# A change to a kernel

A Trainium2 kernel in Tile. Each change is traced through the code before it is run; then its result is given, and at the end why.

## The inputs

From the reference program:

~~~python
D_MODEL = 1024
BATCH = 1
SEQ = 512
DEPTH = 1
CTX_LEN = 256
GRID_W = 64
D_CONV = D_MODEL
CONV_WIDTH = 3
GLA_HEADS = 4
GLA_DK = D_MODEL // (2 * GLA_HEADS)
GLA_DV = D_MODEL // GLA_HEADS
GLA_RANK = 16
GLA_TAU = 16.0
GLA_CHUNK = 64
QK_DIM = GLA_HEADS * GLA_DK
V_DIM = GLA_HEADS * GLA_DV
D_FF = 4 * D_MODEL
N_MOD = 6
RMS_EPS = 1e-6
IN_SPLITS = (D_CONV, D_CONV, D_CONV, QK_DIM, QK_DIM, V_DIM, V_DIM, GLA_RANK, GLA_RANK, D_MODEL, D_MODEL)
N_IN = sum(IN_SPLITS)
kernel_name = "hybrid_shortconv_gla_prefix_dit_block"
_drawn_inputs = setup_inputs
def setup_inputs(seed: int = 0) -> dict:
    key = jax.random.key(seed)
    ks = jax.random.split(key, 24)
    nrm = jax.random.normal
    f32 = jnp.float32
    d = D_MODEL
    return {
        "x": nrm(ks[0], (BATCH, SEQ, d), f32),
        "c": nrm(ks[1], (BATCH, d), f32),
        "ctx": nrm(ks[2], (BATCH, CTX_LEN, d), f32),
        "c_ctx": nrm(ks[3], (d,), f32),
        "w_ada": nrm(ks[4], (DEPTH, d, N_MOD * d), f32) * (0.5 * d ** -0.5),
        "b_ada": nrm(ks[5], (DEPTH, N_MOD * d), f32) * 0.01,
        "g_norm1": 1.0 + 0.01 * nrm(ks[6], (DEPTH, d), f32),
        "w_in": nrm(ks[7], (DEPTH, d, N_IN), f32) * d ** -0.5,
        "b_in": nrm(ks[8], (DEPTH, N_IN), f32) * 0.01,
        "conv_w": nrm(ks[9], (DEPTH, CONV_WIDTH, D_CONV), f32) * CONV_WIDTH ** -0.5,
        "w_conv_out": nrm(ks[10], (DEPTH, D_CONV, d), f32) * D_CONV ** -0.5,
        "w_a2_f": nrm(ks[11], (DEPTH, GLA_RANK, QK_DIM), f32) * GLA_RANK ** -0.5,
        "b_a_f": 1.0 + 0.1 * nrm(ks[12], (DEPTH, QK_DIM), f32),
        "w_a2_b": nrm(ks[13], (DEPTH, GLA_RANK, QK_DIM), f32) * GLA_RANK ** -0.5,
        "b_a_b": 1.0 + 0.1 * nrm(ks[14], (DEPTH, QK_DIM), f32),
        "g_gla_norm": 1.0 + 0.01 * nrm(ks[15], (DEPTH, V_DIM), f32),
        "w_gla_out": nrm(ks[16], (DEPTH, V_DIM, d), f32) * V_DIM ** -0.5,
        "w_o": nrm(ks[17], (DEPTH, d, d), f32) * d ** -0.5,
        "g_norm2": 1.0 + 0.01 * nrm(ks[18], (DEPTH, d), f32),
        "w_up": nrm(ks[19], (DEPTH, d, D_FF), f32) * d ** -0.5,
        "w_down": nrm(ks[20], (DEPTH, D_FF, d), f32) * D_FF ** -0.5,
        "g_final": 1.0 + 0.01 * nrm(ks[21], (d,), f32),
    }
def setup_inputs(seed=0):
    import zlib
    import numpy as np
    out = dict(_drawn_inputs(seed))
    spreads = {}
    factors = {'ctx': 17.419,
     'c_ctx': 25.816,
     'b_ada': 3.232,
     'g_norm1': 21.391,
     'b_in': 23.159,
     'w_a2_f': 5.052,
     'b_a_f': 200.0,
     'w_a2_b': 3.294,
     'b_a_b': 179.631,
     'g_gla_norm': 200.0,
     'g_norm2': 200.0,
     'g_final': 158.323}
    for name, (base, spread) in spreads.items():
        noise = np.random.default_rng([zlib.crc32(name.encode()), seed]).standard_normal(out[name].shape)
        drawn = base * np.exp(spread * noise) if base else spread * noise
        out[name] = __import__('jax').numpy.asarray(drawn.astype(out[name].dtype))
    for name, factor in factors.items():
        out[name] = (out[name] * factor).astype(out[name].dtype)
    return out
~~~

## The kernel

This version passes the check below. Parts that the changes do not touch are left out, as marked.

~~~python
from contextlib import ExitStack
import concourse.bass as bass
import concourse.tile as tile
from concourse import mybir
from concourse._compat import with_exitstack
from concourse.masks import make_identity
F32 = mybir.dt.float32
F32R = mybir.dt.float32r
BF16 = mybir.dt.bfloat16
I32 = mybir.dt.int32
AF = mybir.ActivationFunctionType
ALU = mybir.AluOpType
P = 128
HP = P // 2
D = 1024
SEQ = 512
CTX = 256
KT = D // P
MT = SEQ // P
MC = CTX // P
HEADS = 4
DK = 128
DV = 256
RANK = 16
TAU = 16.0
EPS = 1e-6
GRID_W = 64
D_FF = 4 * D
NFF = D_FF // P
LEVELS = 7
C_XA, C_B, C_C, C_Q, C_K, C_V, C_R = 0, 1024, 2048, 3072, 3584, 4096, 5120
# ... lines 32 to 39 stand in the diff
    es: ExitStack,
    tc: tile.TileContext,
    x, c, ctx, c_ctx, w_ada, b_ada, g_norm1, w_in, b_in, conv_w, w_conv_out,
    w_a2_f, b_a_f, w_a2_b, b_a_b, g_gla_norm, w_gla_out, w_o, g_norm2,
    w_up, w_down, g_final, out,
):
    nc = tc.nc
    x, ctx, w_ada, w_in = x[0], ctx[0], w_ada[0], w_in[0]
    conv_w, w_conv_out, w_gla_out, w_o = conv_w[0], w_conv_out[0], w_gla_out[0], w_o[0]
# ... lines 49 to 57 stand in the diff
            self.engine = engine
        def __getattr__(self, name):
            op = getattr(self.engine, name)
            def traced(*args, **kwargs):
                ins = op(*args, **kwargs)
                if Engine.ordered:
                    tc.keep_in_program_order(ins)
                return ins
            return traced
# ... lines 67 to 74 stand in the diff
    def raw_tile(name):
        return wp.tile([P, 1024], F32, tag="raw", name=name, bufs=NRAW)
    def pinned(ins):
        tc.keep_in_program_order(ins)
    def split(src, hi, lo):
        act.copy(out=hi, in_=src)
        dve.tensor_tensor(out=lo, in0=src, in1=hi.bitcast(F32), op=ALU.subtract)
    def parts_of(name, src):
        got = blk(name + "h", F32R), blk(name + "l", F32R)
        split(src, *got)
        return got
    def weights(name, src):
        raw = raw_tile("r_" + name)
        a, b = src.shape[1], src.shape[2]
        nc.sync.dma_start(out=raw.rearrange("p (a b) -> p a b", a=a), in_=src)
        hi = wp.tile([P, 1024], F32R, tag="hi", name="h_" + name)
# ... lines 91 to 96 stand in the diff
            pe.matmul(ps, l, r, start=False, stop=stop and r is (rl if late else rh))
    def cols(w, c0, n=P):
        return w[:, c0:c0 + n].rearrange("(k p) c -> p k c", p=P)
    def rows(w, k0, c0):
        return w[k0 * P:(k0 + 2) * P, c0:c0 + 512].rearrange("(k p) c -> p k c", p=P)
    def rstd(name, ss, n):
        w = ss.shape[1]
        v = sp.tile([P, w], F32, tag="rs_v", name="v_" + name)
        y = sp.tile([P, w], F32, tag="rs_y", name="y_" + name)
        t = sp.tile([P, w], F32, tag="rs_t", name="t_" + name)
        dve.tensor_scalar(out=v, in0=ss, scalar1=1.0 / n, scalar2=EPS, op0=ALU.mult, op1=ALU.add)
# ... lines 108 to 111 left out
        dve.tensor_scalar(out=t, in0=t, scalar1=-0.5, scalar2=1.5, op0=ALU.mult, op1=ALU.add)
        dve.tensor_tensor(out=y, in0=y, in1=t, op=ALU.mult)
        return y
    def rstd_col(name, first, last, n):
        b, v, y, t = (sp.tile([P, 1], F32, tag="rc_" + i, name=f"{i}_{name}") for i in "bvyt")
        dve.tensor_scalar(out=b, in0=first, scalar1=1.0 / n, scalar2=EPS, op0=ALU.mult, op1=ALU.add)
        act.activation(out=t, in_=last, func=AF.Ln, scale=1.0 / n, bias=b)
        act.activation(out=y, in_=t, func=AF.Exp, scale=-0.5)
        dve.scalar_tensor_tensor(out=v, in0=last, scalar=1.0 / n, in1=b, op0=ALU.mult, op1=ALU.add)
        dve.scalar_tensor_tensor(out=t, in0=y, scalar=y, in1=v, op0=ALU.mult, op1=ALU.mult)
        dve.tensor_scalar(out=t, in0=t, scalar1=-0.5, scalar2=1.5, op0=ALU.mult, op1=ALU.add)
        return y, t
# ... lines 124 to 131 stand in the diff
    def ada_raw(k, q):
        raw = raw_tile(f"wa_{k}_{q}")
        for g in range(2):
            c0 = g * D + k * P
            nc.sync.dma_start(out=raw.rearrange("p (k g m) -> p k g m", k=KT // 2, g=2)[:, :, g, :],
                              in_=w_ada[q * 512:(q + 1) * 512, c0:c0 + P].rearrange("(k p) c -> p k c", p=P))
        return raw
# ... lines 139 to 150 stand in the diff
        return wr
# ... lines 152 to 165 stand in the diff
    vec(nc.gpsimd, vec_a, 16, b_ada)
    vec(nc.gpsimd, vec_a, 64, g_norm1[0])
    vec(nc.gpsimd, vec_a, 72, g_norm2[0])
    vec(nc.gpsimd, vec_a, 80, g_gla_norm[0])
    vec(nc.gpsimd, vec_b, 0, b_in[0:C_LRF])
    vec(nc.gpsimd, vec_b, 48, b_in[C_GA:])
    nc.gpsimd.dma_start(out=vec_b[64:88, :], in_=conv_w.rearrange("t (r q) -> (t r) q", q=P))
    vec(nc.gpsimd, vec_b, 88, b_a_f[0])
    vec(nc.gpsimd, vec_b, 92, b_a_b[0])
    for s, (c0, w) in enumerate(((C_LRF, w_a2_f), (C_LRB, w_a2_b))):
        for i in range(3):
            r0 = 64 * s + 16 * i
            nc.gpsimd.dma_start(out=vec_b[96:97, r0:r0 + 16], in_=b_in[c0:c0 + RANK].unsqueeze(0))
            nc.gpsimd.dma_start(out=a2[r0:r0 + 16, :], in_=w[0])
    nc.sync.dma_start(out=lr_raw, in_=cols(w_in, C_LRF, 2 * RANK))
    col_a = const.tile([P, 88], F32, name="col_a")
    col_b = const.tile([P, 97], F32, name="col_b")
    def ca(i):
        return col_a[:, i:i + 1]
# ... lines 185 to 191 stand in the diff
            dve.scalar_tensor_tensor(out=junk, in0=src, scalar=1.0, in1=src, op0=ALU.mult, op1=ALU.mult, accum_out=dst)
    def scaled(eng, dst, src, scale):
        if eng is act:
            return act.activation(out=dst, in_=src, func=AF.Copy, scale=scale)
        else:
            return dve.tensor_scalar(out=dst, in0=src, scalar1=scale, scalar2=None, op0=ALU.mult)
    def token_sums(toks, ss, m):
        for hf in range(2):
            sum_sq(ss[:, m, hf:hf + 1], toks[m][hf], (act, dve)[hf])
    def token_rstd(name, ss):
        tot = sp.tile([P, ss.shape[1]], F32, tag="rs_s", name="s_" + name)
        dve.tensor_tensor(out=tot, in0=ss[:, :, 0], in1=ss[:, :, 1], op=ALU.add)
        return rstd(name, tot, D)
    def normalized(toks, r, hf, c0=0, c1=512):
# ... lines 206 to 212 left out
    def low_rank_products(ps, h, k0):
        for k in range(k0, k0 + 4):
            g = slice(32 * (k - k0), 32 * (k - k0) + 32)
            pe.matmul(ps[g], lr_raw[:, k, :], h[k], start=k0 == 0, stop=k0 > 0)
    def low_rank_parts(ps, n):
        parts = blk("lrp")[:, 0:n]
        act.copy(out=parts, in_=ps)
        return parts
    def low_rank_sum(parts, n):
        ps = psum("ps_lrs")[:, 0:n]
        pe.matmul(ps, lr_sel, parts, start=True, stop=True)
        return ps
    def constants():
        ps = psum("ps_vb")
        pe.transpose(out=ps[:, 0:97], in_=vec_b, identity=ident[:97, :97])
        dve.tensor_copy(out=col_b, in_=ps[:, 0:97])
        a2h, a2l = blk("a2h", F32R), blk("a2l")
        act.copy(out=a2h, in_=a2)
# ... lines 231 to 238 stand in the diff
    m_01 = const.tile([P, 1], F32, name="m_01")
    m_1, m_2 = row_m[:, 1:2], row_m[:, 2:3]
    a2s = blk("a2s", F32R)
    mod = const.tile([P, KT, 2, 2], F32, name="mod")
    c_hi, c_lo, c_f32, h_f32, wk = [], [], [], [], []
    _, h_hi = big("hh")
    _, h_lo = big("hl")
    def key_weights(k):
        wr = key_raws.pop(k)
        wk.append((blk(f"wkh_{k}", F32R), blk(f"wkl_{k}", F32R)))
        split(wr, *wk[k])
    def mod_products(k):
        psm = psum("ps_mod")
        for kk in range(KT):
            g = slice(32 * (kk % 4), 32 * (kk % 4) + 32)
            w = mod_w[k][kk // 4].rearrange("p (k n) -> p k n", k=KT // 2)
            pe.matmul(psm[g, 0:256], silu_w[:, kk, :], w[:, kk % 4, :], start=kk < 4, stop=kk >= 4)
# ... lines 256 to 262 stand in the diff
        psm = psum("ps_mc")
        for g in range(2):
            pe.matmul(psm[:, 2 * g:2 * g + 2], sm[:, g * P:(g + 1) * P], sel[:, 0:2], start=True, stop=True)
        dve.tensor_scalar(out=mod[:, k, 0, :], in0=psm[:, 0:2], scalar1=ca(16 + k), scalar2=None, op0=ALU.add)
        dve.tensor_scalar(out=mod[:, k, 1, :], in0=psm[:, 2:4], scalar1=ca(24 + k), scalar2=ca(64 + k), op0=ALU.add, op1=ALU.mult)
    def transposed(name, toks, k):
        pst = psum(name)
# ... lines 270 to 272 left out
    def latent_h(k, pst=None):
        pst = pst or transposed("ps_xt", x_tok, k)
        h_f32.append(blk("h_f32"))
        modulated(pst, h_hi[k], h_lo[k], h_f32[k], mod[:, k, 1, 0:1], mod[:, k, 0, 0:1])
    Engine.ordered = True
    dve.tensor_scalar(out=par, in0=par, scalar1=HP - 1, scalar2=None, op0=ALU.bitwise_and)
    dve.tensor_tensor(out=lev, in0=lev, in1=par, op=ALU.bitwise_xor)
    for l in range(LEVELS - 1):
        dve.tensor_scalar(out=masks[:, l, :], in0=lev, scalar1=1 << l, scalar2=None, op0=ALU.is_ge)
    for l in range(LEVELS - 2):
        dve.tensor_tensor(out=masks[:, l, :], in0=masks[:, l, :], in1=masks[:, l + 1, :], op=ALU.subtract)
    dve.tensor_tensor(out=ident2, in0=ident[:, 0:HP], in1=ident[:, HP:P], op=ALU.add)
    dve.tensor_scalar(out=ident2, in0=ident2, scalar1=2.0, scalar2=None, op0=ALU.mult)
    act.copy(out=ones_r, in_=ones)
    tmp_g = const.tile([P, 2, 4], F32, name="tmp_g")
    dve.tensor_reduce(out=tmp_g, in_=ident.rearrange("p (s g r) -> p s g r", s=2, g=4), axis=mybir.AxisListType.X, op=ALU.add)
    dve.tensor_tensor(out=row_m, in0=tmp_g[:, 0, 0:3], in1=tmp_g[:, 1, 0:3], op=ALU.add)
    dve.tensor_tensor(out=m_02, in0=row_m[:, 0:1], in1=row_m[:, 2:3], op=ALU.add)
# ... lines 291 to 297 stand in the diff
                        in_=sel[:, 16 * s:16 * s + 16].unsqueeze(1).to_broadcast([P, 3, RANK]))
    ps = psum("ps_c")
    pe.transpose(out=ps[:, 0:16], in_=vec_a[0:16, :], identity=ident[:16, :16])
    silu_c = const.tile([P, KT, 2], F32, name="silu_c")
    act.activation(out=silu_c, in_=ps[:, 0:16].rearrange("p (s k) -> p k s", s=2), func=AF.Silu)
    dve.tensor_copy(out=silu_w[:, :, 0:2], in_=silu_c)
    mod_w = {0: wa_first}
    pinned(nc.scalar.preload_act_table_set(TABLES))
    ss_x = const.tile([P, MT, 2], F32, name="ss_x")
    for m in range(MT):
        token_sums(x_tok, ss_x, m)
        if m == 2:
            ps = psum("ps_va")
            pe.transpose(out=ps[:, 0:88], in_=vec_a, identity=ident[:88, :88])
# ... lines 312 to 316 left out
    sm = mod_rows(0, psm)
# ... lines 318 to 333 left out
    for k in range(KT):
# ... lines 335 to 351 left out
        for h in range(HEADS):
            if h == 0 and k + 1 < KT:
                sm = mod_rows(k + 1)
            if h == 2 and k + 1 < KT:
                with tc.high_priority(offset=60):
                    mod_cols(k + 1, sm)
                    latent_h(k + 1)
            mm3(ps_k[h], wk[k][0][:, h * P:(h + 1) * P], wk[k][1][:, h * P:(h + 1) * P], h_hi[k], h_lo[k], st, sp_, st)
        mm3(ps_q0, wq[0][:, k, :], wq[1][:, k, :], h_hi[k], h_lo[k], st, sp_)
    class Stream:
        def __init__(self, plan, ahead):
            self.plan, self.ahead = plan, ahead
            self.done, self.used, self.live, self.ready = 0, 0, 0, {}
# ... lines 365 to 371 stand in the diff
            self.used += 1
            self.pump()
            got, w = self.ready.pop(self.used - 1)
            assert got == name, (got, name)
            return w
        def free(self):
            self.live -= 1
            self.pump()
    plan = [("v", rows(w_in, 2 * g, C_V + 512 * hf)) for hf in range(2) for g in range(KT // 2)]
    plan.append(("q", cols(w_in, C_Q + DK)))
    for j in range(KT):
        plan += [("xa", cols(w_in, C_XA + j * P)), ("c", cols(w_in, C_C + j * P)), ("b", cols(w_in, C_B + j * P))]
        if j in (1, 4):
            plan.append(("q", cols(w_in, C_Q + (2 if j == 1 else 3) * DK)))
# ... lines 386 to 393 stand in the diff
        act.activation(out=hi, in_=ps, func=AF.Identity, bias=cb(96))
        dve.tensor_scalar(out=full, in0=ps, scalar1=cb(96), scalar2=None, op0=ALU.add)
        dve.tensor_tensor(out=full, in0=full, in1=hi.bitcast(F32), op=ALU.subtract)
        dve.tensor_scalar(out=full, in0=full, scalar1=m_1, scalar2=None, op0=ALU.mult)
        dve.scalar_tensor_tensor(out=st, in0=hi.bitcast(F32), scalar=m_02, in1=full, op0=ALU.mult, op1=ALU.add)
        return st
    def log_decay(name, st, h, s, dst):
        n = dst.shape[1]
        ps = psum("ps_g" + name)[:, 0:n]
# ... lines 403 to 411 left out
    v_lat = [[None, None] for _ in range(MT)]
    v_ctx = [[None, None] for _ in range(MC)]
    lr_lat = low_rank("l", low_rank_sum(lr_parts, SEQ), SEQ)
    q_t[0] = blk("q_0")
    dve.tensor_scalar(out=q_t[0], in0=ps_q0, scalar1=cb(24), scalar2=float(DK) ** -0.5, op0=ALU.add, op1=ALU.mult)
    for h in range(HEADS):
        k_lat.append(blk(f"k_{h}"))
        act.activation(out=k_lat[h], in_=ps_k[h], func=AF.Identity, bias=cb(28 + h))
    ss_c = const.tile([P, MC, 2], F32, name="ss_c")
    for m in range(MC):
        token_sums(c_tok, ss_c, m)
    r_c = token_rstd("c", ss_c)
    for hf in range(2):
        normalized(c_tok, r_c, hf)
# ... lines 426 to 433 stand in the diff
        s0[h] = blk(f"s0_{h}")
        ls = [blk("cls")[:, 0:CTX] for _ in range(2)]
        w = [blk("cw")[:, 0:CTX] for _ in range(2)]
        for s in range(2):
            log_decay("c", lr_ctx[0], h, s, ls[s])
        dve.memset(w[0][:, CTX - 1:CTX], 0.0)
        dve.memset(w[1][:, 0:1], 0.0)
        yield
        dve.tensor_tensor_scan(out=w[0][:, 0:CTX - 1][:, ::-1], data0=ls[0][:, 1:CTX][:, ::-1],
                                     data1=zero[:, 0:CTX - 1], initial=0.0, op0=ALU.add, op1=ALU.add)
        dve.tensor_tensor_scan(out=w[1][:, 1:CTX], data0=ls[1][:, 0:CTX - 1],
                                     data1=zero[:, 0:CTX - 1], initial=0.0, op0=ALU.add, op1=ALU.add)
# ... lines 446 to 449 left out
        ps = psum("ps_kwt")
# ... lines 451 to 457 left out
        ps = psum("ps_s0")
# ... lines 459 to 462 left out
        act.copy(out=s0[h], in_=ps)
    def scores(name, k, q, off):
        ps = psum(name)[:, 0:MT * HP].rearrange("p (c t) -> p c t", c=MT)
# ... lines 466 to 470 left out
    def values_of(name, vt, h):
        got = []
        for m in range(len(vt)):
            if m % 2 == 0:
                hi, lo = blk(name + "h", F32R), blk(name + "l", F32R)
            ms = slice((m % 2) * DV, (m % 2 + 1) * DV)
# ... lines 477 to 481 left out
    def attention(h):
# ... lines 483 to 497 left out
        ps = scores("ps_sd", kk, q, 0)
# ... lines 499 to 554 left out
        for _ in cst:
# ... lines 556 to 563 left out
        for i in range(MT - 1):
            prev, sb = sb, blk("st")
            ps = psum("ps_st")
            for s in range(2):
                m = orders[s][i]
                cs = slice(s * DV, (s + 1) * DV)
# ... lines 570 to 580 left out
        for m in (1, 2, 0, 3):
            ps = psum("ps_o")[:, 0:DV]
            ms = slice(m * P, (m + 1) * P)
            mm3(ps, *(t[:, ms] for t in sc_p), *vl[m], True, False)
            mm3(ps, *(t[:, ms] for t in lpf_p), *st_p[0][m], False, False)
            mm3(ps, *(t[:, ms] for t in lrb_p), *st_p[1][m], False, True)
            dve.tensor_copy(out=v_of(o_tok, m, h), in_=ps)
            sum_sq(ss[:, m:m + 1], ps, act)
# ... lines 589 to 591 left out
        r = rstd("o", ss, DV)
        for m in range(MT):
            scaled(act, v_of(o_tok, m, h), v_of(o_tok, m, h), r[:, m:m + 1])
        heads_done.append(h)
# ... lines 596 to 602 stand in the diff
            nc.gpsimd.memset(acc[hf], 0.0)
            nc.gpsimd.dma_start(out=acc[hf][0:1, :], in_=b_ada[c0:c0 + 512].unsqueeze(0))
        for k in range(KT):
            wa = raw_tile("wa")
            nc.sync.dma_start(out=wa, in_=w_ada[k * P:(k + 1) * P, i * D:(i + 1) * D])
            for hf in range(2):
                dve.scalar_tensor_tensor(out=acc[hf], in0=wa[:, hf * 512:(hf + 1) * 512], scalar=silu_c[:, k, 0:1],
                                               in1=acc[hf], op0=ALU.mult, op1=ALU.add)
            yield
# ... lines 612 to 618 stand in the diff
        for hf in range(2):
            ps = psum("ps_ar")
            pe.matmul(ps, ones_r, parts[hf][0], start=True, stop=False)
            pe.matmul(ps, ones_r, parts[hf][1], start=False, stop=True)
            act.copy(out=acc[hf], in_=ps)
# ... lines 624 to 627 left out
    sh2 = const.tile([P, KT], F32, name="sh2")
    def second_mods():
        yield from ada_sum(3)
        ps = psum("ps_ac")
        for k in range(KT):
            pe.matmul(ps[:, k:k + 1], ada[3][k // 4][:, (k % 4) * P:(k % 4 + 1) * P], ones[:, 0:1], start=True, stop=True)
# ... lines 634 to 636 left out
        for hf in range(2):
            g2 = blk("g2")
            nc.gpsimd.dma_start(out=g2, in_=g_norm2[0][hf * 512:(hf + 1) * 512].partition_broadcast(P))
            dve.scalar_tensor_tensor(out=ada[4][hf], in0=ada[4][hf], scalar=1.0, in1=g2, op0=ALU.add, op1=ALU.mult)
        yield from ada_rows(2)
    def tiles(name, act, wt):
        ps = psum("ps_" + name)
        for k in range(KT):
            mm3(ps, wt[0][:, k, :], wt[1][:, k, :], act[k][0], act[k][1], k == 0, k == KT - 1)
        return ps
    h_lat = list(zip(h_hi, h_lo))
    def project(name, act=None):
        wt = ws.take(name)
        ps = tiles(name, act or h_lat, wt)
        ws.free()
        return ps
    def context_h():
# ... lines 654 to 660 stand in the diff
            c_f32.append(bf[:, o:o + CTX])
            modulated(pst[:, 0:CTX], c_hi[k], c_lo[k], c_f32[k], mod[:, k, 1, 1:2], mod[:, k, 0, 1:2])
    ya, gate, gb, og = [], [], [], []
    def projections():
        for hf in range(2):
            vb = blk(f"vb_{hf}")
            nc.gpsimd.dma_start(out=vb, in_=b_in[C_V + 512 * hf:C_V + 512 * hf + 512].partition_broadcast(P))
            wv = [ws.take("v") for _ in range(KT // 2)]
            for m in range(MT + MC):
                if hf == 0 and m == 2:
                    context_h()
                if hf == 0 and m == MT:
                    ps = psum("ps_lrc")[:, 0:CTX]
# ... lines 674 to 676 left out
                    for h in range(HEADS):
                        ps = psum("ps_kc")[:, 0:CTX]
                        for k in range(KT):
                            mm3(ps, wk[k][0][:, h * P:(h + 1) * P], wk[k][1][:, h * P:(h + 1) * P], c_hi[k], c_lo[k], k == 0, k == KT - 1)
                        if h % 2 == 0:
                            kb = blk(f"kc_{h}")
                        k_ctx.append(kb[:, CTX * (h % 2):CTX * (h % 2) + CTX])
                        act.activation(out=k_ctx[h], in_=ps, func=AF.Identity, bias=cb(28 + h))
                        if h == 0:
                            lr_ctx.append(low_rank("c", low_rank_sum(lr_parts_c, CTX), CTX))
                        if h % 2 == 0:
                            yield
                ps = psum("ps_v")
                for k in range(KT):
                    hh, hl = (h_hi[k], h_lo[k]) if m < MT else (c_hi[k], c_lo[k])
                    ms = slice((m % MT) * P, (m % MT + 1) * P)
# ... lines 693 to 699 stand in the diff
        def query(h):
            ps = project("q")
            q_t[h] = blk(f"q_{h}")
            dve.tensor_scalar(out=q_t[h], in0=ps, scalar1=cb(24 + h), scalar2=float(DK) ** -0.5, op0=ALU.add, op1=ALU.mult)
        query(1)
        yield
        for j in range(KT):
            xa = blk("xa")
            ps = project("xa")
            act.activation(out=xa, in_=ps, func=AF.Identity, bias=cb(j))
            yield
            ps = project("c")
            dve.scalar_tensor_tensor(out=xa, in0=ps, scalar=cb(16 + j), in1=xa, op0=ALU.add, op1=ALU.mult)
            t = blk("cv")
            act.activation(out=t, in_=xa, func=AF.Copy, scale=cb(64 + 8 + j))
            u3 = xa.rearrange("p (r w) -> p r w", w=GRID_W)
            t3 = t.rearrange("p (r w) -> p r w", w=GRID_W)
            dve.scalar_tensor_tensor(out=t3[:, :, 1:], in0=u3[:, :, :-1], scalar=cb(64 + j), in1=t3[:, :, 1:], op0=ALU.mult, op1=ALU.add)
            dve.scalar_tensor_tensor(out=t3[:, :, :-1], in0=u3[:, :, 1:], scalar=cb(80 + j), in1=t3[:, :, :-1], op0=ALU.mult, op1=ALU.add)
            yield
            ps = project("b")
            dve.scalar_tensor_tensor(out=t, in0=ps, scalar=cb(8 + j), in1=t, op0=ALU.add, op1=ALU.mult)
            ya.append((blk(f"yah_{j}", F32R), blk(f"yal_{j}", F32R)))
            split(t, *ya[j])
            yield
            if j in (1, 4):
                query(2 if j == 1 else 3)
                yield
        for j in range(KT):
            ps = project("ga")
            gate.append(blk("ga"))
# ... lines 731 to 735 left out
        for j in range(KT):
            ps = project("co", ya)
            dve.tensor_tensor(out=gate[j], in0=gate[j], in1=ps, op=ALU.mult)
            yield
    def gates():
        for j in range(KT):
            ps = project("r")
            rg = blk("rg")
            pinned(act.activation(out=rg, in_=ps, func=AF.Silu, bias=cb(40 + j)))
            pst = transposed("ps_ot", o_tok, j)
            dve.scalar_tensor_tensor(out=rg, in0=pst, scalar=ca(80 + j), in1=rg, op0=ALU.mult, op1=ALU.mult)
            og.append((blk(f"ogh_{j}", F32R), blk(f"ogl_{j}", F32R)))
            split(rg, *og[j])
            yield
        for j in range(KT):
            ps = project("gb")
            gb.append(blk("gb"))
            pinned(act.activation(out=gb[j], in_=ps, func=AF.Sigmoid, bias=cb(56 + j)))
            yield
        pinned(nc.scalar.preload_act_table_set(TABLES))
    att, mods = all_attention(), second_mods()
    for i, _ in enumerate(projections()):
        next(att, None)
        if i >= MODS_FROM:
            next(mods, None)
    for _ in att:
        next(mods, None)
    for _ in gates():
        next(mods, None)
    for _ in mods:
        pass
    y = []
    for j in range(KT):
        ps = project("go", og)
        dve.tensor_tensor(out=gb[j], in0=gb[j], in1=ps, op=ALU.mult)
        dve.tensor_tensor(out=gb[j], in0=gate[j], in1=gb[j], op=ALU.add)
        y.append((blk(f"yh_{j}", F32R), blk(f"yl_{j}", F32R)))
        split(gb[j], *y[j])
    x1 = [[None, None] for _ in range(MT)]
    xr = [[None, None] for _ in range(MT)]
    ss2 = const.tile([P, MT, 2], F32, name="ss2")
    for hf in range(2):
        for m in range(MT):
# ... lines 779 to 785 stand in the diff
        x1[m][hf] = t
    ps_y = [psum("ps_y") for _ in range(MT)]
    for g in range(KT // 2):
        wt = ws.take("wo")
        for i in range(2):
            k = 2 * g + i
            for m in range(MT):
                ms = slice(m * P, (m + 1) * P)
                mm3(ps_y[m], y[k][0][:, ms], y[k][1][:, ms], wt[0][:, i, :], wt[1][:, i, :], k == 0, k == KT - 1)
        ws.free()
    _, h2_hi = big("h2h")
    _, h2_lo = big("h2l")
    wo1 = [ws.take("wo") for _ in range(KT // 2)]
    def second_half(m):
        ms = slice(m * P, (m + 1) * P)
        ps = psum("ps_y")
# ... lines 802 to 805 left out
        with tc.high_priority(offset=150):
            residual1(m, 1, ps)
            y_, t_ = rstd_col("n2", ss2[:, m, 0:1], ss2[:, m, 1:2], D)
            dve.tensor_tensor(out=y_, in0=y_, in1=t_, op=ALU.mult)
            xn = []
            for hf in range(2):
                xn.append(blk("xn"))
                dve.scalar_tensor_tensor(out=xn[hf], in0=x1[m][hf], scalar=y_, in1=ada[4][hf], op0=ALU.mult, op1=ALU.mult)
        return xn
    def second_h(m, xn):
        ms = slice(m * P, (m + 1) * P)
        for hf in range(2):
            ps = psum("ps_h2")
            for i in range(4):
                pe.transpose(out=ps[:, i * P:(i + 1) * P], in_=xn[hf][:, i * P:(i + 1) * P], identity=ident)
            for i in range(4):
                k = 4 * hf + i
                hi, lo, bias = h2_hi[k][:, ms], h2_lo[k][:, ms], sh2[:, k:k + 1]
# ... lines 824 to 839 stand in the diff
                residual1(i, 0, ps_y[i])
        xn = second_half(m)
        if m:
            second_h(m - 1, prev)
        prev = xn
    for f in range(EARLY):
# ... lines 846 to 922 stand in the diff
def kernel(**inputs):
    import numpy as _np
    import concourse.bacc as _bacc
# ... lines 926 to 930 left out
    for name in _INS:
        a = _np.ascontiguousarray(inputs[name])
        arrays[f"in_{name}_dram"] = a
        args.append(nc.dram_tensor(f"in_{name}_dram", a.shape, _mybir.dt.from_np(a.dtype), kind="ExternalInput").ap())
    for i, (shape, dtype) in enumerate(_OUTS):
        dt = _mybir.dt.from_np(_np.dtype(dtype))
        args.append(nc.dram_tensor(f"out_{i}_dram", shape, dt, kind="ExternalOutput").ap())
# ... lines 938 to 940 left out
    got = tuple(r.results[0][f"out_{i}_dram"] for i in range(len(_OUTS)))
    return got[0]
~~~

## The check

Each version is built for the chip and then run in the instruction-level simulator with its race detector on. The run must end, and the outputs must be finite and agree with the reference within bounds. A version can fail by a data race, a semaphore race, a deadlock, NaN or inf, wrong values, a read of memory that it has not written, or a refusal by the build. The simulator fills memory that was never written with NaN and refuses most reads of bytes that still belong to an earlier tile. Tile gives a tile its slot at its first write; tiles of one tag take their slots in the order in which the code first writes them, while other ready work may be reordered; a deadlock over slots is found when the kernel is built.

## Change 1, to the kernel above

~~~diff
--- before.py
+++ after.py
@@ -32,8 +32,10 @@
 C_LRF, C_LRB, C_GA, C_GB = 6144, 6160, 6176, 7200
 NRAW = 4
 NW = 5
-NBLK = 52
+NBLK = 35
+NKEEP = 16
 MODS_FROM = 44
+UP_ORDER = [16 * j + 4 * g + i for g in range(4) for j in range(2) for i in range(4)]
 TABLES = "natural_log_exp_and_others"
 @with_exitstack
 def hybrid_block_kernel(
@@ -49,9 +51,10 @@
     w_up, w_down, b_in, b_ada, out = w_up[0], w_down[0], b_in[0], b_ada[0], out[0]
     const = es.enter_context(tc.tile_pool(name="const", bufs=1))
     wp = es.enter_context(tc.tile_pool(name="wp", bufs=NW))
-    bp = es.enter_context(tc.tile_pool(name="bp", bufs=NBLK))
+    kp = es.enter_context(tc.tile_pool(name="kp", bufs=NKEEP))
     sp = es.enter_context(tc.tile_pool(name="sp", bufs=4))
     pp = es.enter_context(tc.tile_pool(name="pp", bufs=8, space=bass.MemoryType.PSUM))
+    bp = tc.alloc_tile_pool(name="bp", bufs=NBLK)
     class Engine:
         ordered = False
         def __init__(self, engine):
@@ -67,8 +70,10 @@
     act, dve, pe = Engine(nc.scalar), Engine(nc.vector), Engine(nc.tensor)
     def blk(name, dt=F32):
         return bp.tile([P, 512], dt, tag="blk", name=name)
+    def kblk(name, dt=F32):
+        return kp.tile([P, 512], dt, tag="kb", name=name)
     def big(name):
-        t = [bp.tile([P, 4, 512], F32R, tag="big", name=f"{name}_{i}", bufs=4) for i in range(2)]
+        t = [kp.tile([P, 4, 512], F32R, tag="big", name=f"{name}_{i}", bufs=4) for i in range(2)]
         return t, [t[k // 4][:, k % 4, :] for k in range(KT)]
     def psum(name):
         return pp.tile([P, 512], F32, tag="ps", name=name)
@@ -91,6 +96,11 @@
         lo = wp.tile([P, 1024], F32R, tag="lo", name="l_" + name)
         split(raw, hi, lo)
         return hi.rearrange("p (a b) -> p a b", a=a), lo.rearrange("p (a b) -> p a b", a=a)
+    def parted(name, src):
+        hi = wp.tile([P, 1024], F32R, tag="hi", name="h_" + name)
+        lo = wp.tile([P, 1024], F32R, tag="lo", name="l_" + name)
+        split(src, hi, lo)
+        return hi.rearrange("p (a b) -> p a b", a=2), lo.rearrange("p (a b) -> p a b", a=2)
     def mm3(ps, lh, ll, rh, rl, start, stop, late=False):
         pe.matmul(ps, lh, rh, start=start, stop=False)
         for l, r in ((ll, rh), (lh, rl)) if late else ((lh, rl), (ll, rh)):
@@ -124,8 +134,8 @@
     def vec(eng, dst, r0, src):
         n = src.shape[0] // P
         eng.dma_start(out=dst[r0:r0 + n, :], in_=src.rearrange("(r q) -> r q", q=P))
-    vec_a = const.tile([88, P], F32, name="vec_a")
-    vec_b = const.tile([97, P], F32, name="vec_b")
+    vec_a = bp.tile([88, P], F32, name="vec_a", bufs=1)
+    vec_b = bp.tile([97, P], F32, name="vec_b", bufs=1)
     tc.keep_in_program_order(nc.scalar.preload_act_table_set("silu_and_others"))
     vec(nc.sync, vec_a, 0, c[0])
     vec(nc.sync, vec_a, 8, c_ctx)
@@ -139,12 +149,12 @@
     wa_first = [ada_raw(0, 0)]
     x_tok = []
     for m in range(MT):
-        t = (blk(f"x_{m}_0"), blk(f"x_{m}_1"))
+        t = (kblk(f"x_{m}_0"), kblk(f"x_{m}_1"))
         for hf in range(2):
             nc.sync.dma_start(out=t[hf], in_=x[m * P:(m + 1) * P, hf * 512:(hf + 1) * 512])
         x_tok.append(t)
     wa_first.append(ada_raw(0, 1))
-    lr_raw = const.tile([P, KT, 2 * RANK], F32, name="lr_raw")
+    lr_raw = bp.tile([P, KT, 2 * RANK], F32, name="lr_raw", bufs=1)
     def key_raw(k):
         wr = blk(f"wk_{k}")
         nc.sync.dma_start(out=wr, in_=w_in[k * P:(k + 1) * P, C_K:C_K + 512])
@@ -152,14 +162,14 @@
     key_raws = {0: key_raw(0)}
     ident = const.tile([P, P], F32, name="ident")
     make_identity(nc, ident)
-    lev = const.tile([P, HP], I32, name="lev")
-    par = const.tile([P, HP], I32, name="par")
+    lev = bp.tile([P, HP], I32, name="lev", bufs=1)
+    par = bp.tile([P, HP], I32, name="par", bufs=1)
     nc.gpsimd.iota(lev, pattern=[[1, HP]], base=0, channel_multiplier=0)
     nc.gpsimd.iota(par, pattern=[[0, HP]], base=0, channel_multiplier=1)
     ones = const.tile([P, P], F32, name="ones")
     nc.gpsimd.memset(ones, 1.0)
     a2 = blk("a2")
-    silu_w = const.tile([P, KT, 32], F32, name="silu_w")
+    silu_w = bp.tile([P, KT, 32], F32, name="silu_w", bufs=1)
     tc.keep_in_program_order(nc.vector.memset(silu_w, 0.0))
     nc.gpsimd.memset(a2, 0.0)
     nc.gpsimd.memset(vec_b[96:97, :], 0.0)
@@ -185,7 +195,7 @@
     def cb(i):
         return col_b[:, i:i + 1]
     def sum_sq(dst, src, eng):
-        junk = bp.tile([P, src.shape[1]], BF16, tag="junk", name="junk", bufs=2)
+        junk = kp.tile([P, src.shape[1]], BF16, tag="junk", name="junk", bufs=2)
         if eng is act:
             act.activation(out=junk, in_=src, func=AF.Square, accum_out=dst)
         else:
@@ -231,8 +241,8 @@
         dve.tensor_tensor(out=a2l, in0=a2, in1=a2h.bitcast(F32), op=ALU.subtract)
         dve.tensor_scalar(out=a2l, in0=a2l, scalar1=m_2, scalar2=None, op0=ALU.mult)
         dve.scalar_tensor_tensor(out=a2s, in0=a2h.bitcast(F32), scalar=m_01, in1=a2l, op0=ALU.mult, op1=ALU.add)
-    masks = const.tile([P, LEVELS - 1, HP], I32, name="masks")
-    ident2 = const.tile([P, HP], F32, name="ident2")
+    masks = bp.tile([P, LEVELS - 1, HP], I32, name="masks", bufs=1)
+    ident2 = bp.tile([P, HP], F32, name="ident2", bufs=1)
     ones_r = const.tile([P, P], F32R, name="ones_r")
     row_m = const.tile([P, 3], F32, name="row_m")
     m_02 = const.tile([P, 1], F32, name="m_02")
@@ -256,7 +266,7 @@
         return psm
     def mod_rows(k, psm=None):
         psm = psm or mod_products(k)
-        sm = sp.tile([P, 256], F32, tag="sm", name="sm", bufs=2)
+        sm = bp.tile([P, 256], F32, tag="sm", name="sm", bufs=2)
         act.copy(out=sm, in_=psm[:, 0:256])
         return sm
     def mod_cols(k, sm):
@@ -291,7 +301,7 @@
     dve.tensor_tensor(out=m_01, in0=row_m[:, 0:1], in1=row_m[:, 1:2], op=ALU.add)
     sel = const.tile([P, 32], F32, name="sel")
     dve.tensor_reduce(out=sel, in_=ident.rearrange("p (g c) -> p c g", g=4), axis=mybir.AxisListType.X, op=ALU.add)
-    lr_sel = const.tile([P, P], F32, name="lr_sel")
+    lr_sel = bp.tile([P, P], F32, name="lr_sel", bufs=1)
     dve.memset(lr_sel, 0.0)
     for s in range(2):
         dve.tensor_copy(out=lr_sel[:, 64 * s:64 * s + 48].rearrange("p (i r) -> p i r", i=3),
@@ -365,7 +375,7 @@
         def pump(self):
             while self.done < len(self.plan) and self.live < NW and self.done < self.used + self.ahead:
                 name, src = self.plan[self.done]
-                self.ready[self.done] = (name, weights(name, src))
+                self.ready[self.done] = (name, src() if callable(src) else weights(name, src))
                 self.done += 1
                 self.live += 1
         def take(self, name):
@@ -386,8 +396,8 @@
     for name, w, c0 in (("ga", w_in, C_GA), ("co", w_conv_out, 0), ("r", w_in, C_R), ("gb", w_in, C_GB), ("go", w_gla_out, 0)):
         plan += [(name, cols(w, c0 + j * P)) for j in range(KT)]
     plan += [("wo", rows(w_o, 2 * g, 512 * hf)) for hf in range(2) for g in range(KT // 2)]
-    plan += [("up", cols(w_up, f * P)) for f in range(NFF)]
-    plan += [("dn", w_down[f * P:(f + 1) * P, :].rearrange("p (a b) -> p a b", a=2)) for f in range(NFF)]
+    plan += [("up", cols(w_up, f * P)) for f in UP_ORDER]
+    plan += [("dn", lambda n=n, p=p: down_weights(n, p)) for n in range(7) for p in range(NFF // 4)]
     ws = Stream(plan, 3)
     def low_rank(name, ps, n):
         full, hi, st = blk("lrf_" + name)[:, 0:n], blk("lrh_" + name, F32R)[:, 0:n], blk("lrs_" + name, F32R)[:, 0:n]
@@ -426,8 +436,8 @@
     lr_ctx = []
     def v_of(vt, cc, h):
         return vt[cc][h // 2][:, (h % 2) * DV:(h % 2 + 1) * DV]
-    o_tok = [[blk(f"o_{m}_{hf}") for hf in range(2)] for m in range(MT)]
-    zero = const.tile([P, CTX], F32, name="zero")
+    o_tok = [[kblk(f"o_{m}_{hf}") for hf in range(2)] for m in range(MT)]
+    zero = bp.tile([P, CTX], F32, name="zero", bufs=1)
     nc.gpsimd.memset(zero, 0.0)
     s0 = [None] * HEADS
     def ctx_state(h):
@@ -596,7 +606,7 @@
     heads_done = []
     ada = {}
     def ada_sum(i):
-        acc = (blk("acc0"), blk("acc1"))
+        acc = (kblk("acc0"), kblk("acc1")) if i == 5 else (blk("acc0"), blk("acc1"))
         ada[i] = acc
         for hf in range(2):
             c0 = i * D + hf * 512
@@ -612,7 +622,8 @@
     def ada_rows(i):
         yield from ada_sum(i)
         acc = ada[i]
-        parts = [(blk("ah", F32R), blk("al", F32R)) for _ in range(2)]
+        new = kblk if i == 5 else blk
+        parts = [(new("ah", F32R), new("al", F32R)) for _ in range(2)]
         for hf in range(2):
             split(acc[hf], *parts[hf])
         yield
@@ -654,7 +665,7 @@
         for k in range(KT):
             pst = transposed("ps_ct", c_tok, k)
             if k % 2 == 0:
-                bh, bl, bf = blk(f"ch_{k}", F32R), blk(f"cl_{k}", F32R), blk("c_f32")
+                bh, bl, bf = kblk(f"ch_{k}", F32R), kblk(f"cl_{k}", F32R), blk("c_f32")
             o = CTX * (k % 2)
             c_hi.append(bh[:, o:o + CTX])
             c_lo.append(bl[:, o:o + CTX])
@@ -693,7 +704,7 @@
                     mm3(ps, hh[:, ms], hl[:, ms], wv[k // 2][0][:, k % 2, :], wv[k // 2][1][:, k % 2, :], k == 0, k == KT - 1)
                     if m == MT + MC - 1 and k % 2:
                         ws.free()
-                vt = blk(f"v_{m}_{hf}")
+                vt = (kblk if m < MT else blk)(f"v_{m}_{hf}")
                 dve.tensor_tensor(out=vt, in0=ps, in1=vb, op=ALU.add)
                 (v_lat if m < MT else v_ctx)[m % MT][hf] = vt
                 yield
@@ -779,7 +790,7 @@
             xr[m][hf] = blk("xr")
             nc.sync.dma_start(out=xr[m][hf], in_=x[m * P:(m + 1) * P, hf * 512:(hf + 1) * 512])
     def residual1(m, hf, ps):
-        t = blk(f"x1_{m}_{hf}")
+        t = kblk(f"x1_{m}_{hf}")
         dve.tensor_tensor(out=t, in0=ps, in1=ada[2][hf], op=ALU.mult)
         dve.tensor_tensor(out=t, in0=t, in1=xr[m][hf], op=ALU.add)
         sum_sq(ss2[:, m, hf:hf + 1], t, act)
@@ -824,16 +835,11 @@
                 pt = ps[:, i * P:(i + 1) * P]
                 act.activation(out=hi, in_=pt, func=AF.Identity, bias=bias)
                 dve.scalar_tensor_tensor(out=lo, in0=pt, scalar=bias, in1=hi.bitcast(F32), op0=ALU.add, op1=ALU.subtract)
-    u, EARLY = [], 3
+    EARLY = 3
     early = []
     def up_half(ps, wt, n0):
         for k in range(KT):
             mm3(ps[:, n0:n0 + 256], wt[0][:, k, :], wt[1][:, k, :], h2_hi[k][:, n0:n0 + 256], h2_lo[k][:, n0:n0 + 256], k == 0, k == KT - 1)
-    def relu_sq(f, ps):
-        t = blk(f"u_{f}")
-        act.activation(out=t, in_=ps, func=AF.Relu)
-        act.activation(out=t, in_=t, func=AF.Square)
-        u.append(t)
     for m in range(MT):
         if m == 0:
             for i in range(MT):
@@ -846,77 +852,133 @@
         early.append((psum("ps_u"), ws.take("up")))
         up_half(*early[f], 0)
     second_h(MT - 1, prev)
+    bp.release()
+    mp = es.enter_context(tc.tile_pool(name="mp", bufs=1, reuse_waits="tile"))
+    ug = [None] * (NFF // 4)
+    def relu_sq(f, ps):
+        g, i = f // 4, f % 4
+        if ug[g] is None:
+            ug[g] = mp.tile([P, 2, 4, 256], F32, tag="ug", name=f"ug_{g}", bufs=NFF // 4)
+        t = kblk("relu")
+        act.activation(out=t, in_=ps, func=AF.Relu)
+        act.activation(out=ug[g][:, :, i, :], in_=t.rearrange("p (n c) -> p n c", n=2), func=AF.Square)
     for f in range(EARLY):
         up_half(*early[f], 256)
         ws.free()
         relu_sq(f, early[f][0])
     h2 = list(zip(h2_hi, h2_lo))
     last_mod = ada_rows(5)
+    NG = NFF // 8
+    a_1 = [lambda g=g: ug[g][:, 0] for g in range(NG)]
+    s_1 = [lambda g=g: ug[g][:, 1] for g in range(NG)]
+    a_2 = [lambda g=g: ug[NG + g][:, 0] for g in range(NG)]
+    a_22 = [lambda g=g: ug[NG + g][:, 1] for g in range(NG)]
+    LEFT = (a_2, a_1, s_1, s_1, a_2, s_1, a_22)
+    def left_step(n, g):
+        if n == 2:
+            dve.tensor_tensor(out=s_1[g](), in0=s_1[g](), in1=a_22[g](), op=ALU.subtract)
+        elif n == 3:
+            dve.tensor_tensor(out=s_1[g](), in0=s_1[g](), in1=a_1[g](), op=ALU.subtract)
+        elif n == 4:
+            dve.tensor_tensor(out=a_2[g](), in0=a_2[g](), in1=s_1[g](), op=ALU.add)
+        elif n == 5:
+            dve.scalar_tensor_tensor(out=s_1[g](), in0=s_1[g](), scalar=-1.0, in1=a_22[g](), op0=ALU.mult, op1=ALU.subtract)
+    def left_parts(n, b):
+        src = LEFT[n][b // 2]()[:, 2 * (b % 2):2 * (b % 2) + 2].rearrange("p a b -> p (a b)")
+        got = [mp.tile([P, 512], F32R, tag="ap" + i, name=f"ap{i}_{n}_{b}", bufs=3) for i in "hl"]
+        split(src, *got)
+        return [t.rearrange("p (a m c) -> p a m c", a=2, m=2) for t in got]
+    t_big = [kp.tile([P, 4, 512], F32, tag="big", name=f"t_{i}", bufs=4) for i in range(4)]
+    t_raw = [t_big[p // 2][:, 2 * (p % 2):2 * (p % 2) + 2, :] for p in range(8)]
+    def quarter(j, hf, p):
+        return rows(w_down, 16 * j + 2 * p, 512 * hf)
+    def added(dst, src):
+        nc.gpsimd.dma_start(out=dst, in_=src, accum_op=ALU.add)
+    def down_weights(n, p):
+        flat = t_raw[p].rearrange("p a b -> p (a b)")
+        if n in (0, 4, 5):
+            raw = raw_tile(f"r_dn{n}")
+            r3 = raw.rearrange("p (a b) -> p a b", a=2)
+            nc.sync.dma_start(out=r3, in_=quarter(*{0: (1, 0), 4: (1, 1), 5: (0, 1)}[n], p))
+            if n == 5:
+                added(r3, quarter(1, 1, p))
+            return parted("dn", raw)
+        if n == 1:
+            nc.sync.dma_start(out=t_raw[p], in_=quarter(0, 0, p))
+        else:
+            added(t_raw[p], quarter(*{2: (0, 1), 3: (1, 1), 6: (1, 0)}[n], p))
+        return parted("dn", flat)
+    for f in UP_ORDER[EARLY:]:
+        relu_sq(f, project("up", h2))
+        next(last_mod, None)
+        if f >= NFF // 2 and f % 4 == 3:
+            left_step(2, f // 4 - NG)
     gf = []
     for hf in range(2):
-        gf.append(blk(f"gf_{hf}"))
+        gf.append(kblk(f"gf_{hf}"))
         nc.gpsimd.dma_start(out=gf[hf], in_=g_final[hf * 512:(hf + 1) * 512].partition_broadcast(P))
-    def u_split(f):
-        s = (blk("uh", F32R), blk("ul", F32R))
-        split(u[f], *s)
-        return s
-    us = {}
-    for f in range(EARLY, NFF):
-        relu_sq(f, project("up", h2))
-        next(last_mod, None)
-        if f >= NFF - 2:
-            us[f - NFF + 2] = u_split(f - NFF + 2)
-    TAIL = 4
-    ps_d = [[psum("ps_d") for _ in range(2)] for _ in range(MT)]
-    def down(f, m, hf, wt):
-        ms = slice(m * P, (m + 1) * P)
-        mm3(ps_d[m][hf], us[f][0][:, ms], us[f][1][:, ms], wt[0][:, hf, :], wt[1][:, hf, :], f == 0, f == NFF - 1)
-    for f in range(NFF - TAIL):
-        us[f + 2] = u_split(f + 2)
-        wt = ws.take("dn")
-        for m in range(MT):
-            for hf in range(2):
-                down(f, m, hf, wt)
-        ws.free()
-    wd = []
-    for f in range(NFF - TAIL, NFF):
-        if f + 2 < NFF:
-            us[f + 2] = u_split(f + 2)
-        wd.append(ws.take("dn"))
     ss3 = const.tile([P, MT, 3], F32, name="ss3")
-    for m in range(MT):
-        ms, last = slice(m * P, (m + 1) * P), m == MT - 1
-        pieces = [(0, 0, 512), (1, 0, 256), (1, 256, 512)] if last else [(0, 0, 512), (1, 0, 512)]
-        tmp = [blk("x2_tmp") for _ in range(2)]
-        for i, (hf, c0, c1) in enumerate(pieces):
-            cs = slice(c0, c1)
-            ps, x2, tt = ps_d[m][hf][:, cs], x1[m][hf][:, cs], tmp[hf][:, cs]
-            if i == 2:
-                dve.tensor_tensor(out=tt, in0=ps, in1=ada[5][hf][:, cs], op=ALU.mult)
-                dve.tensor_tensor(out=x2, in0=x2, in1=tt, op=ALU.add)
-                ps = psum("ps_e")[:, cs]
-            for f, wt in zip(range(NFF - TAIL, NFF), wd):
-                mm3(ps, us[f][0][:, ms], us[f][1][:, ms], wt[0][:, hf, cs], wt[1][:, hf, cs], i == 2 and f == NFF - TAIL, f == NFF - 1)
-            with tc.high_priority(offset=100 if last else 0):
-                dve.tensor_tensor(out=tt, in0=ps, in1=ada[5][hf][:, cs], op=ALU.mult)
-                dve.tensor_tensor(out=x2, in0=x2, in1=tt, op=ALU.add)
-                sum_sq(ss3[:, m, i:i + 1], x2, act)
-                if last and i == 1:
-                    dve.tensor_tensor(out=ss3[:, m, 0:1], in0=ss3[:, m, 0:1], in1=ss3[:, m, 1:2], op=ALU.add)
-            if m >= MT - 2:
-                (dve if i == 2 else nc.gpsimd).tensor_tensor(out=tt, in0=x2, in1=gf[hf][:, cs], op=ALU.mult)
-        with tc.high_priority(offset=100 if last else 0):
-            y3, t3 = rstd_col("n3", ss3[:, m, 0:1], ss3[:, m, i:i + 1], D)
-            if not last:
-                dve.tensor_tensor(out=y3, in0=y3, in1=t3, op=ALU.mult)
+    def product(n, ps, first, last, parts, upto=16):
+        for b in range(2 * NG):
+            if b % 2 == 0 and 2 <= n < 5:
+                left_step(n + 1, b // 2)
+            lp = parts.pop(0)
+            nxt = (n, b + 2) if b + 2 < 2 * NG else (n + 1, b + 2 - 2 * NG)
+            wt = ws.take("dn")
+            for i in range(2):
+                for m in range(2):
+                    mm3(ps[m], lp[0][:, i, m, :], lp[1][:, i, m, :], wt[0][:, i, :], wt[1][:, i, :], first and b + i == 0, last and b == 2 * NG - 1 and i == 1)
+            ws.free()
+            if nxt[0] < 7:
+                parts.append(left_parts(*nxt))
+    def pair(name):
+        return [psum(name) for _ in range(2)]
+    def add_to(m, hf, src):
+        t = kblk("x2_tmp")
+        dve.tensor_tensor(out=t, in0=src, in1=ada[5][hf], op=ALU.mult)
+        dve.tensor_tensor(out=x1[m][hf], in0=x1[m][hf], in1=t, op=ALU.add)
+    def finished(m):
         for hf in range(2):
-            if last:
-                dve.tensor_scalar(out=tmp[hf], in0=tmp[hf], scalar1=y3, scalar2=t3, op0=ALU.mult, op1=ALU.mult)
-            elif m == MT - 2:
-                scaled(act, tmp[hf], tmp[hf], y3)
-            else:
-                dve.scalar_tensor_tensor(out=tmp[hf], in0=x1[m][hf], scalar=y3, in1=gf[hf], op0=ALU.mult, op1=ALU.mult)
-            (nc.sync, act)[hf].dma_start(out=out[m * P:(m + 1) * P, hf * 512:(hf + 1) * 512], in_=tmp[hf])
+            sum_sq(ss3[:, m, hf:hf + 1], x1[m][hf], act)
+        y3, t3 = rstd_col("n3", ss3[:, m, 0:1], ss3[:, m, 1:2], D)
+        dve.tensor_tensor(out=y3, in0=y3, in1=t3, op=ALU.mult)
+        for hf in range(2):
+            dve.scalar_tensor_tensor(out=x1[m][hf], in0=x1[m][hf], scalar=y3, in1=gf[hf], op0=ALU.mult, op1=ALU.mult)
+            (nc.sync, act)[hf].dma_start(out=out[m * P:(m + 1) * P, hf * 512:(hf + 1) * 512], in_=x1[m][hf])
+    parts = [left_parts(0, 0), left_parts(0, 1)]
+    ps_b = pair("ps_db")
+    product(0, ps_b, True, True, parts)
+    ps_a = pair("ps_da")
+    product(1, ps_a, True, True, parts)
+    for m in range(2):
+        add_to(m, 0, ps_b[m])
+        add_to(m, 0, ps_a[m])
+    ps_c = pair("ps_dc")
+    product(2, ps_c, True, True, parts)
+    q = []
+    for m in range(2):
+        q.append(kblk("q"))
+        act.copy(out=q[m], in_=ps_c[m])
+    product(3, ps_a, False, True, parts)
+    for m in range(2):
+        t = mp.tile([P, 512], F32, tag="tmp", name="w", bufs=1)
+        dve.tensor_tensor(out=t, in0=q[m], in1=ps_a[m], op=ALU.subtract)
+        add_to(m, 1, t)
+    ps_b = pair("ps_db")
+    product(4, ps_b, True, True, parts)
+    for m in range(2):
+        add_to(m, 1, ps_b[m])
+        finished(m)
+    product(5, ps_a, False, True, parts)
+    for m in range(2):
+        dve.tensor_tensor(out=q[m], in0=q[m], in1=ps_a[m], op=ALU.subtract)
+        add_to(2 + m, 1, q[m])
+        add_to(2 + m, 0, ps_a[m])
+    ps_d = pair("ps_dd")
+    product(6, ps_d, True, True, parts)
+    for m in range(2):
+        add_to(2 + m, 0, ps_d[m])
+        finished(2 + m)
 _INS = ['x', 'c', 'ctx', 'c_ctx', 'w_ada', 'b_ada', 'g_norm1', 'w_in', 'b_in', 'conv_w', 'w_conv_out',
         'w_a2_f', 'b_a_f', 'w_a2_b', 'b_a_b', 'g_gla_norm', 'w_gla_out', 'w_o', 'g_norm2', 'w_up', 'w_down', 'g_final']
 _OUTS = [((1, 512, 1024), 'float32')]
~~~

### Trace

1. Hunks in order.
 - Constants: `NBLK` 52 to 35; new `NKEEP = 16` and `UP_ORDER`.
 - Pools: new `kp`; `bp` is now opened last through `alloc_tile_pool`.
 - `kblk` uses tag "kb" with 16 slots of 2 KiB. "big" and "junk" move to `kp`.
 - `parted` splits a raw tile without its own DMA.
 - `vec_a`, `vec_b`, `lr_raw`, `lev`, `par`, `silu_w`, `masks`, `ident2`, `lr_sel`, `zero` and `sm` move to `bp`.
 - `x_tok`, `o_tok`, `ch`/`cl`, the latent `v`, `x1` and the buffers of `ada[5]` move to "kb".
 - The stream accepts callables; "up" follows `UP_ORDER`; "dn" becomes 7 x 8 computed weights.
 - `bp.release()` is followed by pool `mp` with tags "ug", "aph", "apl" and "tmp".
 - The down projection becomes seven half-size products with accumulating DMAs.

2. Is the seven-product algebra right? Write A for the activations by token half and K half, and B for `w_down` quarters.
 - The left sides are A12, A11, X = A21-A22, X-A11, A12+X-A11, A11-A21 and A22 (`left_step` 5 gives -(X-A11)-A22 = A11-A21).
 - The right sides are B21, B11, T = B11+B12, T+B22, B22, B12+B22 and T+B22+B21.
 - C11 = P0+P1.
 - P2-P1-P3 = A11·B12 + A11·B22 - X·B22; adding P4 gives A11·B12 + A12·B22 = C12.
 - P2-(P1+P3+P5) = A21·B12 + A22·B22 = C22.
 - P1+P3+P5+P6 = A21·B11 + A22·B21 = C21.
 The signs in `add_to` and in the two subtractions match.

3. Are the left operands updated too early? In `product(2)`, b=0 runs `left_step(3, 0)`. Parts (2,0) and (2,1) were split at b=6 and 7 of `product(1)`. At b=2, group 1 changes after parts (2,2) and (2,3) were split at b=0 and 1. At b=6, group 3 changes after (2,6) and (2,7) were split at b=4 and 5, and part (3,0) then reads the updated group 0. `UP_ORDER` runs f=0..3, 16..19, 4..7 and so on, so `left_step(2, 0)` at f=19 finds `ug[0]` and `ug[4]` full. Pops are 56; pushes are 2+54.

4. Does `ps_a` survive between products? `product(3, ps_a, False, ...)` begins with start=False on a bank whose bits product 1 set. The Trainium skill's PSUM page says such a matmul adds where the bit is set, and that VectorE and ScalarE accesses leave the bits alone. No other group opens that bank, because the tile lives on until the last `ps_a` read.

5. Are the accumulating DMAs legal? `nc.gpsimd.dma_start(out=dst, in_=src, accum_op=ALU.add)` issues from GpSimd. The DMA page ties accumulation to that path and warns about another access to the same bytes in flight. Here the previous DMA and the split's reads are accesses to the same tile, which Tile tracks as dependencies. `t_big` takes its slots from `h2_hi`/`h2_lo`, first written during product 0, after the last up matmul in the code.

6. Is any `bp` tile used after `bp.release()`? The printed later code uses `x1`, `gf`, `ada[5]`, its parts, "relu", "x2_tmp", `q`, "junk", `h2_hi`/`h2_lo`, `t_big` (all `kp`), `silu_c`, `ones_r`, `ss3` (const), the `rstd_col` tiles (`sp`), stream and raw tiles (`wp`), PSUM tiles and those of `mp` itself. None is from `bp`.

7. Do 16 "kb" slots carry the early part? `x` takes 8, then `v_0_0` and `v_1_0`, then 8 context halves of which two reuse `x` slots, then the other six `v`: 16 live. `o_tok` needs the context slots, free after the last context trip of hf=1. Whether attention writes `o_tok` only after that depends on yields in left-out lines, so this stays undecided.

8. Do 35 "blk" slots carry the rest? The tightest printed place is the loop `ps = project("go", og)`. The `blk` tiles written in the code before it and still needed are:
 - `og`: 8 pairs of `blk(f"ogh_{j}", F32R), blk(f"ogl_{j}", F32R)`, 16 tiles, all read by every "go" product up to j=7;
 - `gate`: 8 tiles, read by `in0=gate[j], in1=gb[j]`;
 - `gb`: 8 tiles;
 - `ada[4]` and `ada[2]`: 2 tiles each from `(blk("acc0"), blk("acc1"))`, since only `i == 5` goes to `kblk`.
 Sum: 16+8+8+4 = 36. The line `for _ in mods: pass` puts all `ada` work before the loop, and `ada[4]` is read in `second_half`, `ada[2]` in `residual1`, both later. The left-out lines inside `second_mods` do not alter the two `acc` pairs that these later reads name.

9. Can 36 tiles pass through 35 slots by reordering? Suppose the last of them is `gb[7]`. Weights for the first "go" tiles are split ahead of it by the stream, so PE can do "go" 0 and DVE can do the two updates of `gb[0]`, which need no new slot. That frees `gate[0]`, and `gb[7]` gets it. So one tile over the limit does not by itself stop the machine.

10. What comes next? Live now: `og` 16, `gb` 8, `gate[1..7]` 7, `ada` 4, which is 35 of 35. The next first writes are `blk(f"yh_0")` and `blk(f"yl_0")` from `split(gb[j], *y[j])`.
 - `yh_0` needs a slot. `gb[0]` frees only after the subtraction that writes `yl_0`.
 - `gate[1]` frees only after DVE's updates of j=1. In the code these stand behind that subtraction.
 - `og` frees only after "go" 7 on PE. The stream's `ahead` of 3 lets at most go_0..go_3 stand before `y_0` in the code; the split of go_4 stands in `project` of j=1, after `act.copy(out=hi, in_=src)` of `yh_0`.
 - `ada[2]` and `ada[4]` free only in the later residual code.
 In the code, every release stands behind the waiting write. In code order the need is 16+8+7+4+2 = 37 slots.

11. Did the former version have room? Moved tiles account for at most 16 "kb" slots, but at this loop `x_tok`, `o_tok`, `v` and the context halves are no longer needed. The move relieves nothing here, while the count fell from 52 to 35. With 52 slots the 37 fit.

12. Does space fail first? With 35 slots `bp` is 70 KiB plus about 8.75 KiB; `kp` is about 66 KiB and `wp` 56 KiB, about 201 KiB together. The small `const` and `sp` tiles include left-out ones, so no exact total can be formed; no overflow shows against about 208 KiB.

13. Weighing: the arithmetic, left-operand order and DMA legality close. The step-10 shortage is counted in code order with 35 slots, and it ranks above the open point of step 7, which would be a slot cycle. The forecast is that slot allocation gets stuck at the "go" loop and the build reports a deadlock.

Verdict before the run: it deadlocks (chance of passing: 8 in 100).

### Result

The version deadlocked.

~~~text
DeadlockException: Deadlock detected!
Tile stl_3297 (needed by I-3299, InstTensorTensor from kernel.py::65) is waiting for a slot of tag 'blk' of pool 'bp' (bufs=35); all of that tag's slots are held by a2s_149, k_3_698, kc_2_1143, kxh_3237, kxl_3238, lpf_2654, lrb_2655, lrs_c_1064, lrs_l_684, q_3_2850, s0_2_2732, sc_2676, st_3286, sth_3296, v_4_1_1618, v_5_1_1684, vlh_3241, vlh_3247, vll_3242, vll_3248, xa_3253, yah_0_1953, yah_1_2153, yah_2_2387, yah_3_2577, yah_4_2787, yah_5_3048, yah_6_3221, yal_0_1954, yal_1_2154, yal_2_2388, yal_3_2578, yal_4_2788, yal_5_3049, yal_6_3222.
Tile h_ga_3585 (needed by I-3587, InstTensorCopy from kernel.py::65) is waiting for a slot of tag 'hi' of pool 'wp' (bufs=5); all of that tag's slots are held by h_ga_3256, h_ga_3320, h_ga_3382, h_ga_3445, h_ga_3504.
Tile wa_3788 (needed by I-3789, InstDMACopy from kernel.py::617) is waiting for a slot of tag 'raw' of pool 'wp' (bufs=4); all of that tag's slots are held by r_ga_3583, r_ga_3647, r_ga_3718, wa_3714.
If the tiles on a line above must be live at the same time, raise bufs= for their tag or give some of them another tag.
  line 1000, in kernel: with _tile.TileContext(nc) as tc:
~~~

## Why change 1 failed

Another version passed the same check. Against the failing version (the hunks that bear on the fault; 7 others are left out):

~~~diff
--- before.py
+++ after.py
@@ -32,7 +32,7 @@
 C_LRF, C_LRB, C_GA, C_GB = 6144, 6160, 6176, 7200
 NRAW = 4
 NW = 5
-NBLK = 35
+NBLK = 36
 NKEEP = 16
 MODS_FROM = 44
 UP_ORDER = [16 * j + 4 * g + i for g in range(4) for j in range(2) for i in range(4)]
@@ -730,7 +730,8 @@
             yield
             ps = project("b")
             dve.scalar_tensor_tensor(out=t, in0=ps, scalar=cb(8 + j), in1=t, op0=ALU.add, op1=ALU.mult)
-            ya.append((blk(f"yah_{j}", F32R), blk(f"yal_{j}", F32R)))
+            new = kblk if j in (5, 6) else blk
+            ya.append((new(f"yah_{j}", F32R), new(f"yal_{j}", F32R)))
             split(t, *ya[j])
             yield
             if j in (1, 4):
@@ -760,7 +761,7 @@
             yield
         for j in range(KT):
             ps = project("gb")
-            gb.append(blk("gb"))
+            gb.append(kblk("gb"))
             pinned(act.activation(out=gb[j], in_=ps, func=AF.Sigmoid, bias=cb(56 + j)))
             yield
         pinned(nc.scalar.preload_act_table_set(TABLES))
~~~

The cut `NBLK = 52` to `NBLK = 35` leaves tag "blk" at least one slot short while attention is interleaved with `projections()`. The message lists all 35 holders:

- 14 `yah`/`yal` tiles for j = 0 to 6
- 21 others: `xa`, `a2s`, `k_3`, `kc_2`, `q_3`, `s0_2`, `sc`, `lpf`, `lrb`, `st`, `sth`, two `lrs`, two `kx`, two `vlh`, two `vll`, `v_4_1` and `v_5_1`

`stl_3297`, wanted by I-3299, would be the 36th. It is likely the low half of the state split; that line is left out.

The `ya` pairs are read only by `project("co", ya)`, which comes after the "ga" loop. Attention's tiles likely free only behind I-3299, because tiles of one tag take their slots in the order in which the code first writes them, and the later `blk` tiles that attention needs come after `stl_3297`. The full `h_ga` and raw slots are likely consequences.

In the first kernel the same moment holds those 36 plus 4 `o_tok` halves (heads 0 and 1; `s0_2` shows head 2 at work, and it writes its own only after its states) and 4 latent `v` halves, 44 of 52 (counted, not run). The change moved 8 tiles off the tag here but removed 17 slots.

`NBLK = 36` and `new = kblk if j in (5, 6) else blk` cure it: four tiles leave and one slot is added. They take "kb" to 4 + 4 + 4 = 12 at that point, and to 8 + 4 + 4 = 16 once head 2 writes its `o_tok` halves. The rule is Tile's slot order, stated in the check and the message.

On a chip. The build stops while the instructions are being ordered, so no program exists and nothing reaches a chip.

The trace in hindsight. Deadlock on "blk" was reached, by way of a later place than the one that stopped the build. Steps 8 to 10 decided it. Step 13 is false: "slot allocation gets stuck at the "go" loop". It stuck earlier, at `stl_3297`, with `ya` held and no "go" weights among the listed tiles.

The other numbers recount correctly, 36 and 37 in steps 8 and 10 included, these two as counts in code order. The "go" shortage is one in code order, and whether it would stop the build was not run. The passing version lacks it: `gb.append(kblk("gb"))` takes eight tiles off the tag, so the need there peaks at j = 6 with `og` 16, `ada` 4, `y` 14 and `gate[7]`, 35 of 36; `og` is free before `yh_7` is written.

Step 7 rested on left-out lines; no "kb" wait is listed, so nothing was stuck there at the stop. Attention's own live tiles were never counted.

To carry over. When a change cuts a tag's slot count and moves some of its tiles to another pool, compare slots removed with tiles relieved at every interleaved stage. Include long-lived lists such as `ya` that wait for a later loop.
